# A change to a kernel

A Trainium2 kernel in Tile. Each change is traced through the code before it is run; then its result is given, and at the end why.

## The inputs

From the reference program:

~~~python
D_MODEL = 2048
BATCH = 1
SEQ = 256
DEPTH = 2
N_MIXERS = 3
ROPE_THETA = 500000.0
ROPE_FRACTION = 4
Q_BLOCK = 128
NORM_EPS = 1e-6
ADA_CHUNKS = 6
FFN_HIDDEN = -(-8 * D_MODEL // (3 * 256)) * 256
DA_HEADS = D_MODEL // 128
DA_QK_DIM = 64
DA_V_DIM = 2 * DA_QK_DIM
DA_Q_COLS = DA_HEADS * 2 * DA_QK_DIM
DA_IN = 2 * DA_Q_COLS + DA_HEADS * DA_V_DIM
SSD_INNER = 2 * D_MODEL
SSD_HEAD_DIM = 64
SSD_HEADS = SSD_INNER // SSD_HEAD_DIM
SSD_GROUPS = 8
SSD_HPG = SSD_HEADS // SSD_GROUPS
SSD_STATE = 128
SSD_CONV = 4
SSD_CHUNK = 128
SSD_CONV_DIM = SSD_INNER + 2 * SSD_GROUPS * SSD_STATE
SSD_IN = SSD_INNER + SSD_CONV_DIM + SSD_HEADS
SA_HEADS = D_MODEL // 128
SA_KV_HEADS = 4
SA_HEAD_DIM = 128
SA_REP = SA_HEADS // SA_KV_HEADS
IDX_HEADS = 16
IDX_DIM = 64
TOPK_MAX = 256
SA_IN = SA_HEADS * SA_HEAD_DIM + 2 * SA_KV_HEADS * SA_HEAD_DIM + IDX_HEADS * IDX_DIM + IDX_DIM + IDX_HEADS
kernel_name = 'hybrid_diffattn_ssd_dsa_block'
~~~

The reference program's inputs, by name, type and shape:

~~~text
x: float32 [1, 256, 2048]
c: float32 [1, 2048]
positions: int32 [1, 256]
norm1_g: float32 [2, 2048]
norm2_g: float32 [2, 2048]
ada_w: float32 [2, 2048, 12288]
ada_b: float32 [2, 12288]
ffn_w_gate_up: float32 [2, 2048, 11264]
ffn_w_down: float32 [2, 5632, 2048]
da_w_in: float32 [1, 2048, 6144]
da_w_out: float32 [1, 2048, 2048]
da_q_norm_g: float32 [1, 64]
da_k_norm_g: float32 [1, 64]
da_lambda_q1: float32 [1, 64]
da_lambda_k1: float32 [1, 64]
da_lambda_q2: float32 [1, 64]
da_lambda_k2: float32 [1, 64]
da_subln_g: float32 [1, 128]
ssd_w_in: float32 [1, 2048, 10304]
ssd_conv_w: float32 [1, 4, 6144]
ssd_conv_b: float32 [1, 6144]
ssd_dt_bias: float32 [1, 64]
ssd_a_log: float32 [1, 64]
ssd_d_skip: float32 [1, 64]
ssd_norm_g: float32 [1, 4096]
ssd_w_out: float32 [1, 4096, 2048]
sa_w_in: float32 [0, 2048, 4176]
sa_w_out: float32 [0, 2048, 2048]
sa_q_norm_g: float32 [0, 128]
sa_k_norm_g: float32 [0, 128]
sa_idx_k_norm_g: float32 [0, 64]
~~~

## The kernel

This version passes the check below. Parts that the changes do not touch are left out, as marked.

~~~python
import math
from collections import deque
from contextlib import ExitStack
import concourse.bass as bass
import concourse.tile as tile
from concourse import mybir
from concourse.bass_isa import ReduceOp
from concourse.masks import make_identity
from concourse._compat import with_exitstack
F32 = mybir.dt.float32
F32R = mybir.dt.float32r
BF16 = mybir.dt.bfloat16
I32 = mybir.dt.int32
AF = mybir.ActivationFunctionType
ALU = mybir.AluOpType
AX = mybir.AxisListType
PSUM = bass.MemoryType.PSUM
D = 2048
T = 256
F = 5632
EPS = 1e-6
NEG = -1.0e30
INV_FREQ = [1.0, 0.1939227432012558, 0.03760603070259094, 0.007292664609849453,
            0.0014142135623842478, 0.00027424818836152554, 5.3182957344688475e-05,
            1.0313385246263351e-05]
LAMBDA_INIT = 0.8 - 0.6 * math.exp(-0.3 * 0)
RAW_BUFS = 7
W_BUFS = 4
RIPE = 1
PACE = 2
N_EARLY = 8
EPI = 2
METER = 2000.0
def two_pi_parts():
    r = 2.0 * math.pi
    c1 = math.floor(r * 512.0) / 512.0
    r -= c1
    c2 = math.floor(r * 2.0 ** 21) / 2.0 ** 21
    r -= c2
    c3 = math.floor(r * 2.0 ** 33) / 2.0 ** 33
    return c1, c2, c3, r - c3
@with_exitstack
def block_kernel(ctx: ExitStack, tc: tile.TileContext, x, c, positions, norm1_g, norm2_g, ada_w, ada_b,
# ... lines 44 to 49 left out
        def __init__(self, engine, key, cost):
            self.engine, self.key, self.cost = engine, key, cost
        def __getattr__(self, name):
            fn = getattr(self.engine, name)
            def issue(dst, *a, **k):
                load[self.key] += self.cost(dst, a, k)
                return fn(dst, *a, **k)
            return issue
    def columns(ap):
        n = 1
        for d in ap.shape[1:]:
            n *= d
        return n
    pe = Metered(pe, "pe", lambda d, a, k: columns(d) * (0.42 if a and a[0].dtype == F32R else 0.84) + 3)
    dve = Metered(dve, "dve", lambda d, a, k: columns(d) * 1.04 + 65)
    const = ctx.enter_context(tc.tile_pool(name="const", bufs=1))
    rawp = ctx.enter_context(tc.tile_pool(name="rawp", bufs=RAW_BUFS))
    wp = ctx.enter_context(tc.tile_pool(name="wp", bufs=W_BUFS))
    actp = ctx.enter_context(tc.tile_pool(name="actp", bufs=8))
    rowp = ctx.enter_context(tc.tile_pool(name="rowp", bufs=1))
    t2 = ctx.enter_context(tc.tile_pool(name="t2", bufs=4))
    sm = ctx.enter_context(tc.tile_pool(name="sm", bufs=16))
    psum = ctx.enter_context(tc.tile_pool(name="psum", bufs=4, space=PSUM))
    ctx.enter_context(tc.manual_schedule())
    def bank(tag):
        return psum.tile([128, 512], F32, tag=tag, name=tag, bufs={"mm": 4, "wk": 3, "po": 1}[tag])
    def tmp(name="tmp"):
        return t2.tile([128, 512], F32, tag="t2", name=name)
    def small(n, name="sm"):
        return sm.tile([128, 8], F32, tag="sm", name=name)[:, :n]
    def bcast(ap1, n):
        return bass.AP(tensor=ap1.tensor, offset=ap1.offset, ap=[[0, 128], [1, n]])
    fifo = deque()
    lagging = []
    waiting = {"u": 0, "a": 0}
    limit = {"u": W_BUFS, "a": 4}
    jobs = deque()
    ripe = deque()
    ada = {"rate": 0.0, "acc": 0.0}
    free = {"wk": 3, "po": 1, "epi": EPI, "e0": 3, "e1": 1, "on": 1}
    def take(what, n=1):
        while free[what] < n:
            yield
        free[what] -= n
    def give(what, n=1):
        free[what] += n
    active = []
    pending = deque()
    gap = {"n": 0}
    hurry = []
    def step_all():
        for g in list(active):
            if next(g, StopIteration) is StopIteration:
                active.remove(g)
        gap["n"] -= 1
        if pending and gap["n"] <= 0 and pending[0][0]():
            _, g, n = pending.popleft()
            gap["n"] = n
            if next(g, StopIteration) is not StopIteration:
                active.append(g)
    def room():
        if not ada.get("metered"):
            return True
        if max(load["dve"] + 1200.0 * len(ripe), load["dma"]) > load["pe"] + ada["metered"]:
            return False
        return True
    def tick():
        while ripe and ripe[0][0] <= 0:
            ripe.popleft()[1]()
        for r in ripe:
            r[0] -= 1
        ada["acc"] = min(ada["acc"] + ada["rate"], 4.0)
        for k in ("dve", "dma"):
            load[k] = max(load[k], load["pe"] - 4000.0)
        while ada["acc"] >= 1.0 and jobs and room():
            jobs.popleft()()
            ada["acc"] -= 1.0
        if not jobs:
            ada["acc"] = 0.0
        step_all()
    def flush_jobs():
        while jobs or ripe:
            while ripe:
                ripe.popleft()[1]()
            if jobs:
                jobs.popleft()()
    def flush_steps():
        while active or pending:
            step_all()
    def step_until(gen):
        while gen in active:
            step_all()
    def pop():
        kind, fn = fifo.popleft()
        if kind == "c":
            fn()
            return
        if waiting["u"] <= 1:
            low_parts()
        done = fn()
        waiting[kind] -= 1 if done is None else done
        if kind == "u":
            tick()
    def flush():
        low_parts()
        while fifo:
            pop()
    def call(fn):
        fifo.append(("c", fn))
    def split_unit(w, row, col, n, p=wp):
        raw = rawp.tile([128, 2, 512], F32, tag="raw", name="raw")
        load["dma"] += 1460.0
        sp.dma_start(raw[:, :, :n], w[row:row + 256, col:col + n].rearrange("(a p) n -> p a n", p=128))
        wh = p.tile([128, 2, 512], F32R, tag="wh", name="wh", bufs=W_BUFS)
        wl = p.tile([128, 2, 512], F32R, tag="wl", name="wl", bufs=W_BUFS)
        act.copy(wh[:, :, :n], raw[:, :, :n])
        low_parts()
        lagging.append(lambda: dve.tensor_tensor(wl[:, :, :n], raw[:, :, :n], wh[:, :, :n].bitcast(F32),
                                                 op=ALU.subtract))
        return wh, wl
    def low_parts():
        while lagging:
            lagging.pop(0)()
    def push_unit(w, row, col, n, mm):
        while waiting["u"] >= limit["u"]:
            pop()
        u = split_unit(w, row, col, n)
        waiting["u"] += 1
        fifo.append(("u", lambda: mm(u)))
    def push_raw(w, row, col, fn):
        while waiting["a"] >= limit["a"]:
            pop()
        raw = rawp.tile([128, 2, 512], F32, tag="raw", name="raw")
        load["dma"] += 1460.0
        sp.dma_start(raw, w[row:row + 256, col:col + 512].rearrange("(a p) n -> p a n", p=128))
        waiting["a"] += 1
        fifo.append(("a", lambda: fn(raw)))
    def products(ps, hl, half, w, n, first, last):
        h, l = hl
        wh, wl = w
        for a in range(2):
            k = 2 * half + a
            pe.matmul(ps[:, :n], h[:, k, :], wh[:, a, :n], start=first and a == 0, stop=False)
            pe.matmul(ps[:, :n], h[:, k, :], wl[:, a, :n], start=False, stop=False)
            pe.matmul(ps[:, :n], l[:, k, :], wh[:, a, :n], start=False, stop=last and a == 1)
    class Banks:
        def __init__(self, tags=("mm", "mm")):
            self.tags = tags
            self.b = None
        def __call__(self):
            if self.b is None:
                self.b = [bank(t) for t in self.tags]
            return self.b
    tail = []
    def push_k4(bk, hq, w, row, col, n, first, last, keep=False, between=None):
        def run(u, half):
            def block(b):
                products(bk()[b], hq()[b], half, u, n, first and half == 0, last and half == 1)
            if keep:
                tail.append(block)
                return 0
            for b in range(2):
                block(b)
                if hurry and b == 0:
                    step_all()
            return 1
        for half in range(2):
            push_unit(w, row + half * 256, col, n, lambda u, half=half: run(u, half))
            if between and half == 0:
                between()
        if keep:
            low_parts()
    def split_act(src):
        h = actp.tile([128, 4, 128], F32R, tag="ah", name="ah")
        l = actp.tile([128, 4, 128], F32R, tag="al", name="al")
        act.copy(h, src)
        dve.tensor_tensor(l, src, h.bitcast(F32), op=ALU.subtract)
        return h, l
    ident = const.tile([128, 128], F32, name="ident")
    make_identity(nc, ident)
    class Columns:
        def __init__(self, groups):
            self.groups = groups
            self.st = rawp.tile([128, 8, 128], F32, tag="raw", name="stage")
            for i, (_, aps) in enumerate(groups):
                r = 0
                for a in aps:
                    pool.dma_start(self.st[r:r + a.shape[0], i, :], a)
                    r += a.shape[0]
        def finish(self, i):
            t = self.groups[i][0]
            n = t.shape[1]
            ps = bank("wk")
            pe.transpose(ps[:, :n], self.st[:n, i, :], ident[:n, :n])
            dve.tensor_copy(t, ps[:, :n])
    gcols = const.tile([128, 65], F32, name="gcols")
    bias_cols = [const.tile([128, 64], F32, name=f"bias{l}") for l in range(2)]
    bias_rows = ada_b.rearrange("l (v k p) -> l v k p", v=6, p=128)
    crows = rowp.tile([16, 128], F32, tag="acc", name="crows", bufs=2)
# ... lines 249 to 256 left out
    cT = const.tile([128, 16], F32, name="cT")
    act.activation(cT, ps[:, :16], AF.Silu)
    xt = [const.tile([128, D], F32, name=f"x_{b}") for b in range(2)]
    xq = [[xt[b][:, q * 512:(q + 1) * 512] for q in range(4)] for b in range(2)]
    ones = const.tile([128, 1], F32, name="ones")
    pool.memset(ones, 1.0)
    neghalf = const.tile([128, 16], F32, name="neghalf")
    pool.memset(neghalf, -0.5)
    c32 = const.tile([128, 1], F32, name="c32")
# ... lines 266 to 269 left out
    subc = const.tile([128, 1], F32, name="subc")
    def rstd_of(ss, n, count, name):
        v = small(n, name)
        pool.tensor_scalar(v, ss, 1.0 / count, EPS, op0=ALU.mult, op1=ALU.add)
        pool.tensor_tensor(v, v, neghalf[:, :n], op=ALU.pow)
        return v
    ssq = [[const.tile([128, 4], F32, name=f"ssq_{l}_{b}") for b in range(2)] for l in range(2)]
    def square_sum(src, dst):
        j = tmp("junk")
        act.activation(j, src, AF.Square, accum_out=dst)
    mods = {}
    def ada_job(layer, vec, finish, gate=False):
        st = {}
        last = 16 if gate else 15
        def unit(hf, k):
            def run():
                col = vec * D + hf * 1024
                raw = rawp.tile([128, 2, 512], F32, tag="raw", name="raw")
                rv = raw.rearrange("p a n -> p (a n)")
                load["dma"] += 1460.0
                if k == 16:
                    sp.dma_start(rv, bcast(ada_b[layer, col:col + 1024], 1024))
                else:
                    sp.dma_start(rv, ada_w[layer, k * 128:(k + 1) * 128, col:col + 1024])
                def use():
                    if k == 0:
                        st["acc"] = rowp.tile([128, 1024], F32, tag="acc", name="acc", bufs=2)
                        dve.tensor_scalar(st["acc"], rv, cT[:, 0:1], None, op0=ALU.mult)
                    else:
                        acc = st["acc"]
                        dve.scalar_tensor_tensor(acc, rv, 1.0 / 128.0 if k == 16 else cT[:, k:k + 1], acc,
                                                 op0=ALU.mult, op1=ALU.add)
                    if k == last:
                        acc = st["acc"]
                        ripe.append([1, lambda: finish(acc, hf)])
                ripe.append([RIPE, use])
            return run
        for hf in range(2):
            for k in range(last + 1):
                jobs.append(unit(hf, k))
    def to_cols(acc, finish):
        def steps():
            yield from take("wk")
            ps = bank("wk")
            for k in range(8):
                pe.matmul(ps[:, k:k + 1], acc[:, k * 128:(k + 1) * 128], ones, start=True, stop=True)
            yield
            finish(ps[:, :8])
            give("wk")
        active.append(steps())
    def fin_shift(key, bias):
        t = mods["T", key] = const.tile([128, 16], F32, name=f"sh{key}")
        def f(acc, hf):
            sl = slice(8 * hf, 8 * hf + 8)
            to_cols(acc, lambda ps: dve.tensor_tensor(t[:, sl], ps, bias[:, sl], op=ALU.add))
        return f
    def fin_scale(key, bias, g):
        t = mods["S", key] = const.tile([128, 16], F32, name=f"sc{key}")
        def f(acc, hf):
            sl = slice(8 * hf, 8 * hf + 8)
            def finish(ps):
                dve.tensor_tensor(t[:, sl], ps, bias[:, sl], op=ALU.add)
                dve.scalar_tensor_tensor(t[:, sl], t[:, sl], 1.0, g[:, sl], op0=ALU.add, op1=ALU.mult)
            to_cols(acc, finish)
        return f
    def fin_gate(key):
        def f(acc, hf):
            if hf == 0:
                mods["G", key] = rowp.tile([128, D], F32, tag="gate", name="gate")
            for i in range(2):
                o = hf * 1024 + i * 512
                pool.partition_all_reduce(mods["G", key][:, o:o + 512], acc[:, i * 512:(i + 1) * 512], 128,
                                          ReduceOp.add)
        return f
    class Norm:
        def __init__(self, par, S, Tm):
            self.par, self.S, self.Tm = par, S, Tm
            self.ps, self.r = {}, {}
            self.h = {q: [None, None] for q in range(4)}
        def rstd(self, b):
            s = small(1, "ssum")
            dve.tensor_reduce(s, ssq[self.par][b], axis=AX.X, op=ALU.add)
            self.r[b] = rstd_of(s, 1, D, "rstd")
        def scaled(self, b, q, on_dve=False):
            xn = tmp("xn")
            if on_dve:
                dve.tensor_scalar(xn, xq[b][q], self.r[b], None, op0=ALU.mult)
            else:
                act.mul(xn, xq[b][q], self.r[b])
            return xn
        def transposes(self, b, q, xn, tag="wk"):
            ps = bank(tag)
            for i in range(4):
                pe.transpose(ps[:, i * 128:(i + 1) * 128], xn[:, i * 128:(i + 1) * 128], ident)
            self.ps[b, q] = ps
        def finish(self, b, q, on_act=False, later=False):
            ps = self.ps.pop((b, q))
            hm = tmp("hm")
            h = actp.tile([128, 4, 128], F32R, tag="ah", name="ah")
            l = actp.tile([128, 4, 128], F32R, tag="al", name="al")
            hm3 = hm.rearrange("p (k t) -> p k t", k=4)
            for a in range(2):
                for i in (2 * a, 2 * a + 1):
                    k = 4 * q + i
                    o, p = hm3[:, i, :], ps[:, i * 128:(i + 1) * 128]
                    if on_act:
                        act.activation(o, p, AF.Identity, bias=self.Tm[:, k:k + 1], scale=self.S[:, k:k + 1])
                    else:
                        dve.tensor_scalar(o, p, self.S[:, k:k + 1], self.Tm[:, k:k + 1],
                                          op0=ALU.mult, op1=ALU.add)
            for a in range(2):
                k2 = slice(2 * a, 2 * a + 2)
                act.copy(h[:, k2, :], hm3[:, k2, :])
            self.h[q][b] = (h, l)
            def low():
                for a in range(2):
                    k2 = slice(2 * a, 2 * a + 2)
                    dve.tensor_tensor(l[:, k2, :], hm3[:, k2, :], h[:, k2, :].bitcast(F32), op=ALU.subtract)
            if later:
                return low
            low()
        def push(self, w, col, n, bk, after=None):
            for q in range(4):
                push_k4(bk, lambda q=q: self.h[q], w, q * 512, col, n, q == 0, q == 3)
                if after and q == 1:
                    call(after)
    def ahead_unit(end, i):
        w, col, n = end["next"]
        end.setdefault("xs", []).append(split_unit(w, i * 256, col, n, end["xp"]))
    def cross(end, norm, w, col, n, bk, leave):
        resid, xs = end["resid"], end["xs"]
        def first(b, q, halves=(0, 1)):
            for i in halves:
                products(bk()[b], norm.h[q][b], i, xs[2 * q + i], n, q == 0 and i == 0, False)
        flush()
        for t in tail:
            t(0)
        resid(0)
        norm.rstd(0)
        xn0, xn1 = norm.scaled(0, 0, True), norm.scaled(0, 1)
        for t in tail[:-1]:
            t(1)
        norm.transposes(0, 0, xn0)
        norm.transposes(0, 1, xn1)
        tail[-1](1)
        waiting["u"] -= len(tail)
        tail.clear()
        norm.finish(0, 0)
        low = norm.finish(0, 1, True, True)
        xn2 = norm.scaled(0, 2)
        resid(1)
        low()
        norm.rstd(1)
        xn = {}
        def scale():
            xn[0] = norm.scaled(1, 0, True)
            xn[1] = norm.scaled(1, 1)
        push_k4(bk, lambda: norm.h[2], w, 1024, col, n, False, False, between=scale)
        first(0, 0)
        norm.transposes(0, 2, xn2)
        first(0, 1, (0,))
        norm.transposes(1, 0, xn[0])
        norm.transposes(1, 1, xn[1], "po")
        first(0, 1, (1,))
        norm.finish(1, 0)
        low = norm.finish(1, 1, True, True)
        low2 = norm.finish(0, 2, False, True)
        low()
        low2()
        low_parts()
        xn2 = norm.scaled(1, 2)
        xn3 = norm.scaled(0, 3)
        first(1, 0)
        first(1, 1, (0,))
        norm.transposes(1, 2, xn2)
        first(1, 1, (1,))
        leave()
        norm.finish(1, 2, True)
        norm.transposes(0, 3, xn3)
        push_k4(bk, lambda: norm.h[3], w, 1536, col, n, False, True,
                between=lambda: norm.transposes(1, 3, norm.scaled(1, 3), "po"))
        norm.finish(0, 3)
        low_parts()
        norm.finish(1, 3, True)
    def residual(ps, b, ch, gate, par, final=False):
        t = tmp("res")
        dve.tensor_tensor(t, ps, gate[:, ch * 512:(ch + 1) * 512], op=ALU.mult)
        dve.tensor_tensor(xq[b][ch], xq[b][ch], t, op=ALU.add)
        if final:
            q = sp if ch == 3 else pool
            q.dma_start(out[0, b * 128:(b + 1) * 128, ch * 512:(ch + 1) * 512], xq[b][ch])
        else:
            square_sum(xq[b][ch], ssq[par][b][:, ch:ch + 1])
    def residuals(bk, ch, key, par, final=False, blocks=(0, 1)):
        for b in blocks:
            residual(bk()[b], b, ch, mods["G", key], par, final)
    ph = ExitStack()
    dc = ph.enter_context(tc.tile_pool(name="dc", bufs=1))
    op_ = ph.enter_context(tc.tile_pool(name="op", bufs=8))
    pha = ExitStack()
    dp = pha.enter_context(tc.tile_pool(name="dp", bufs=1))
    cT32 = dp.tile([128, 512], F32, tag="on", name="cT32", bufs=1).rearrange("p (k m) -> p k m", m=32)
    dve.tensor_copy(cT32, cT[:, :, None].to_broadcast([128, 16, 32]))
    posi = dc.tile([128, 2], I32, name="posi")
    pool.dma_start(posi, positions.rearrange("o (b t) -> t (o b)", t=128))
    gbs, gcol = {}, {}
    for nm, g in (("q", q_g), ("k", k_g)):
        gbs[nm] = dc.tile([128, 16], F32, name=f"gb{nm}")
        pool.dma_start(gbs[nm], bcast(g[0], 16))
        gcol[nm] = dc.tile([128, 1], F32, name=f"gc{nm}")
        for cc in range(2):
            pool.dma_start(gcol[nm][64 * cc:64 * cc + 64, :], g[0].rearrange("(d o) -> d o", o=1))
    lv = cols0.st[:, 4:6, :].rearrange("p a (i d) -> p (a i) d", d=64)
    for i, v in enumerate((lq1, lk1, lq2, lk2)):
        pool.dma_start(lv[:, i, :], bcast(v[0], 64))
    ls = dc.tile([128, 2], F32, name="ls")
    def rotary_tables():
        posf = dc.tile([128, 2], F32, name="posf")
        dve.tensor_copy(posf, posi)
        ang = dc.tile([128, 2, 8], F32, name="ang")
        for i in range(8):
            dve.tensor_scalar(ang[:, :, i], posf, INV_FREQ[i], None, op0=ALU.mult)
        lm = tmp("lm")[:, :128].rearrange("p (i d) -> p i d", i=2)
        dve.tensor_tensor(lm, lv[:, 0:4:2, :], lv[:, 1:4:2, :], op=ALU.mult)
        dve.tensor_reduce(ls, lm, axis=AX.X, op=ALU.add)
        yield
        parts = two_pi_parts()
        trig = []
        for name, off in (("sin", 0.0), ("cos", 0.25)):
            t = dc.tile([128, 2, 8], F32, name=name)
            kk = dc.tile([128, 2, 8], F32, name=name + "k")
            kh = dc.tile([128, 2, 8], F32, name=name + "h")
            dve.tensor_scalar(kk, ang, 1.0 / (2.0 * math.pi), off, op0=ALU.mult, op1=ALU.add)
            dve.tensor_scalar(kk, kk, 1.5 * 2.0 ** 23, None, op0=ALU.add)
            dve.tensor_scalar(kk, kk, -1.5 * 2.0 ** 23, None, op0=ALU.add)
            dve.tensor_scalar(kh, kk, 1.5 * 2.0 ** 35, None, op0=ALU.add)
            dve.tensor_scalar(kh, kh, -1.5 * 2.0 ** 35, None, op0=ALU.add)
            dve.tensor_tensor(kk, kk, kh, op=ALU.subtract)
            yield
            src = ang
            for p in parts[:3]:
                dve.scalar_tensor_tensor(t, kh, -p, src, op0=ALU.mult, op1=ALU.add)
                dve.scalar_tensor_tensor(t, kk, -p, t, op0=ALU.mult, op1=ALU.add)
                src = t
            dve.tensor_tensor(kk, kk, kh, op=ALU.add)
            dve.scalar_tensor_tensor(t, kk, -parts[3], t, op0=ALU.mult, op1=ALU.add)
            if off:
                dve.tensor_scalar(t, t, math.pi / 2, None, op0=ALU.add)
# ... lines 518 to 527 left out
        for nm, sc in (("q", 0.125), ("k", 1.0)):
            gb, gc = gbs[nm], gcol[nm]
            A = dc.tile([128, 2, 16], F32, name=f"A{nm}")
            Bt = dc.tile([128, 2, 16], F32, name=f"B{nm}")
# ... lines 532 to 545 left out
    nlam = dc.tile([128, 1], F32, name="nlam")
    negm = dc.tile([128, 128], BF16, name="negm")
# ... lines 548 to 550 left out
    identb = dc.tile([128, 128], BF16, name="identb")
    dve.tensor_copy(identb, ident)
    S0 = const.tile([128, 16], F32, name="S0")
    T0 = const.tile([128, 16], F32, name="T0")
    norm_a = Norm(0, S0, T0)
    hT = norm_a.h
    def push_mods(q, item):
        sl = slice(4 * q, 4 * q + 4)
        for vec in range(2):
            st = {}
            def use(raw, u, st=st, vec=vec):
                if u == 0:
                    st["ps"] = bank(("po", "wk")[vec])
                for a in range(2):
                    k = 2 * u + a
                    g = k % 4
                    pe.matmul(st["ps"][32 * g:32 * g + 32, :], cT32[:, k, :], raw[:, a, :], start=(k < 4),
                              stop=(k >= 12), tile_position=(0, 32 * g), skip_group_check=True)
                if u == 7:
                    st["sb"] = tmp("adasb")
                    act.copy(st["sb"], st["ps"])
            def finish(st=st, vec=vec):
                ps2 = bank("wk")
                for i in range(4):
                    pe.matmul(ps2[:, i:i + 1], st["sb"][:, i * 128:(i + 1) * 128], c32, start=True, stop=True)
                t = S0 if vec else T0
                dve.tensor_tensor(t[:, sl], ps2[:, :4], b_cols[0, vec][:, sl], op=ALU.add)
                if vec:
                    dve.scalar_tensor_tensor(t[:, sl], t[:, sl], 1.0, n1c[0][:, sl], op0=ALU.add, op1=ALU.mult)
# ... lines 580 to 595 left out
    def epilogue(nm, dst, n, src):
# ... lines 597 to 617 left out
        for b in range(2):
            rt = dp.tile([128, 8, 16], F32, tag="rt", name="rt", bufs=2)
# ... lines 620 to 641 left out
    def complete(n, src, in_psum):
        hg, i = keys[n]
        nm = ("q", "k", "v")[i]
        def ahead():
            return hg >= 2 and (begun, ended)[i == 2][hg - 2] < 3
        if in_psum:
            while ahead():
                step_all()
            if i < 2:
                tiles = []
                for b in range(2):
                    t = dp.tile([128, 512], F32, tag="qn", name="qn", bufs=2)
# ... lines 654 to 656 left out
        def steps(src=src):
            while ahead():
                yield
            if i == 2:
                v = dp.tile([128, 2, 512], F32, tag="v", name="v", bufs=2)
                for b in range(2):
                    act.copy(v[:, b, :], src[b])
                ready[n] = v
            else:
                dst = dp.tile([128, 4, 256], F32, tag=f"{nm}T", name=f"{nm}T", bufs=2)
                yield from epilogue(nm, dst, n, src)
# ... lines 668 to 673 left out
    def attend(hg, qb, heads):
        qT, kT = ready[index[hg, 0]], ready[index[hg, 1]]
        begun[hg] += 1
        nk, nh = (qb + 1) * 128, len(heads)
        yield from take("wk", 2)
        sc = [bank("wk"), bank("wk")]
        s3 = [t.rearrange("p (h k) -> p h k", k=nk) for t in sc]
        for i, h in enumerate(heads):
            for cc in range(2):
                r = slice(64 * cc, 64 * cc + 64)
                o = s3[cc][:, i, :]
                pe.matmul(o, qT[r, h, qb * 128:(qb + 1) * 128], kT[r, h, :nk], start=True, stop=False)
                pe.matmul(o[:, nk - 128:], identb, negm, start=False, stop=True)
        yield from take("e0")
        yield from take("e1")
# ... lines 689 to 693 left out
        for cc in range(2):
            m, n = mx[:, 4 * cc:4 * cc + nh], sums[:, 4 * cc:4 * cc + nh]
            dve.tensor_reduce(m, s3[cc], axis=AX.X, op=ALU.max, negate=True)
            ex = dp.tile([128, 512], F32, tag=f"e{cc}", name=f"e{cc}", bufs=(3, 1)[cc])
            ex = ex.rearrange("p (h k) -> p h k", h=nh)
# ... lines 699 to 724 left out
        yield
        while index[hg, 2] not in ready:
            yield
        v = ready[index[hg, 2]]
        if heads[0] == 0:
            yield from take("po")
            pos[hg, qb] = bank("po")
        while (hg, qb) not in pos:
            yield
        po = pos[hg, qb]
        for i, h in enumerate(heads):
            for kb in range(qb + 1):
                pe.matmul(po[:, h * 128:(h + 1) * 128], a[:, i, kb * 128:(kb + 1) * 128],
                          v[:, kb, h * 128:(h + 1) * 128], start=(kb == 0), stop=(kb == qb))
        give("e0")
# ... lines 740 to 746 left out
        for h in range(4):
            hs = slice(h * 128, (h + 1) * 128)
            act.activation(sq[:, hs], po[:, hs], AF.Square, accum_out=ss[:, h:h + 1])
        on = dp.tile([128, 512], F32, tag="on", name="on", bufs=1)
        act.copy(on, po)
        give("po")
        yield
        pool.tensor_tensor(ss, ss, r0, op=ALU.mult)
# ... lines 755 to 770 left out
        oh = op_.tile([128, 4, 128], F32R, tag="oh", name="oh")
        ol = op_.tile([128, 4, 128], F32R, tag="ol", name="ol")
# ... lines 773 to 780 left out
    def push_early(n, q, half):
# ... lines 782 to 784 left out
        bk = part[n, "bk"]
        def run(u):
            for b in range(2):
                products(bk()[b], hT[q][b], half, u, 512, half == 0, half == 1)
        push_unit(wi, q * 512 + half * 256, i * D + hg * 512, 512, run)
        if half == 1:
            def collect():
                if q == 0:
                    tg = ("oh", "ol")[n % 2]
                    part[n] = [op_.tile([128, 4, 128], F32, tag=tg, name=f"part{tg}")
                               .rearrange("p a n -> p (a n)") for b in range(2)]
                for b in range(2):
                    if q == 0:
                        act.copy(part[n][b], bk()[b])
                    else:
                        dve.tensor_tensor(part[n][b], part[n][b], bk()[b], op=ALU.add)
                if q == 3:
                    complete(n, part[n], False)
            call(collect)
    ada_job(0, 3, fin_shift("f0", b_cols[0, 3]))
    ada_job(0, 4, fin_scale("f0", b_cols[0, 4], n2c[0]))
    ada_job(0, 2, fin_gate("m0"), gate=True)
    xns = {}
    e0s = [dp.tile([128, 512], F32, tag="e0", name="e0", bufs=3) for b in range(2)]
    e1s = [dp.tile([128, 512], F32, tag=t, name=t, bufs=n) for t, n in (("e0", 3), ("e1", 1))]
    vs = dp.tile([128, 2, 512], F32, tag="v", name="v", bufs=2)
# ... lines 811 to 815 left out
        elif i == 7:
            def small_columns():
                for k in range(3):
                    cols0.finish(k)
                dve.tensor_scalar(subc, gcols[:, 64:65], 1.0 - LAMBDA_INIT, None, op0=ALU.mult)
            call(small_columns)
        elif i in (6, 9):
            b = i // 9
            def squares():
                for q in range(4):
                    square_sum(xq[b][q], ssq[0][b][:, q:q + 1])
                norm_a.rstd(b)
            call(squares)
        elif i == 11:
            def normed():
                for q in range(4):
                    for b in range(2):
                        t = xns[b, q] = (tmp("xn") if q == 0 else (e0s, e1s, vs)[q - 1][b])
                        act.mul(t, xq[b][q], norm_a.r[b])
            call(normed)
    LAG = 7
    todo = deque()
    span = [0, 0]
    scale_finish = {}
    def item(i, q):
        if q == 0:
            first_item(i)
            return
        if i == (1 if q == 1 else 2):
            call(scale_finish[q - 1])
        if i == (2 if q == 1 else 4):
            call(lambda: [norm_a.finish(b, q - 1) for b in range(2)])
        p = 16 * (q - 1) + i
        if p == 3:
            flush()
        if p == 4 or i == LAG and q > 1:
            todo.extend((n, q - 1, half) for n in range(n_early) for half in range(2))
            span[:] = p, 16 * q + LAG - 1
        while todo and len(todo) * (span[1] - span[0]) > 2 * n_early * (span[1] - p):
            push_early(*todo.popleft())
    for q in range(4):
        if q == 1:
            call(lambda: active.append(rotary_tables()))
            call(lambda: ada.update(rate=2.0, metered=METER))
        scale_finish[q] = push_mods(q, lambda i, q=q: item(i, q))
    for k in range(len(todo)):
        if k == 2:
            call(scale_finish[3])
        elif k == 4:
            call(lambda: [norm_a.finish(b, 3) for b in range(2)])
        push_early(*todo.popleft())
    call(lambda: ada.update(rate=2.0))
    for n in range(n_early):
        for half in range(2):
            push_early(n, 3, half)
    for n in range(n_early, 12):
        hg, i = keys[n]
        bk = Banks()
        norm_a.push(wi, i * D + hg * 512, 512, bk)
        call(lambda n=n, bk=bk: complete(n, bk(), True))
    wo = da_out[0]
    call(lambda: hurry.append(1))
    bks = [Banks(t) for t in (("mm", "mm"), ("mm", "mm"), ("wk", "wk"), ("wk", "po"))]
    for ch in (0, 1):
        for g in range(3):
            push_k4(bks[ch], lambda g=g: oT[g], wo, g * 512, ch * 512, 512, g == 0, False)
    call(flush_steps)
    call(lambda: (hurry.clear(), ada.update(rate=1.0, metered=0)))
    for ch in (0, 1):
        push_k4(bks[ch], lambda: oT[3], wo, 3 * 512, ch * 512, 512, False, True)
    end = {"next": (ffn_gu[0], 0, 512)}
    for ch in (2, 3):
        for g in range(4):
            if (ch, g) == (3, 0):
                pha.close()
                phx = ExitStack()
                end["xp"] = phx.enter_context(tc.tile_pool(name="xp0", bufs=1))
            if ch == 3:
                ahead_unit(end, g)
            push_k4(bks[ch], lambda g=g: oT[g], wo, g * 512, ch * 512, 512, g == 0, g == 3, ch == 3 and g >= 2)
            if (ch, g) == (2, 3):
                call(flush_jobs)
            if (ch, g) in ((2, 3), (3, 0), (3, 1)):
                call(lambda i={3: 0, 0: 1, 1: 2}[g]: residuals(bks[i], i, "m0", 1))
    def leave_da():
        phx.close()
        ph.close()
    def dump(end):
        flush()
        for b in range(2):
            for t in tail:
                t(b)
            end["resid"](b)
        end["leave"]()
        for b in range(2):
            sp.dma_start(out[0, b * 128:(b + 1) * 128, :], xt[b])
    end.update(resid=lambda b: residuals(bks[3], 3, "m0", 1, blocks=(b,)), leave=leave_da)
    if upto == "da":
        dump(end)
        return
    def ffn(layer, end, first_jobs, final):
        key = f"f{layer}"
        st = {}
        top, low = ExitStack(), ExitStack()
        wgu, wdn = ffn_gu[layer], ffn_dn[layer]
        norm = Norm(1, mods["S", key], mods["T", key])
        def enter():
            end["leave"]()
            if layer == 0:
                ssd_consts()
            st["low"] = low.enter_context(tc.tile_pool(name=f"low{layer}", bufs=1))
            st["top"] = top.enter_context(tc.tile_pool(name=f"top{layer}", bufs=1))
            first_jobs()
            ada.update(rate=len(jobs) / 164, metered=0)
        aT = []
        def gate_done(bk, sg):
            for b in range(2):
                s = tmp("sg")
                act.activation(s, bk()[b], AF.Silu)
                sg.append(s)
        def up_done(j, bk, sg):
            for b in range(2):
                dve.tensor_tensor(sg[b], sg[b], bk()[b], op=ALU.mult)
            def rest():
                yield
                at = []
                for b in range(2):
                    ps = bank("wk")
                    for i in range(4):
                        pe.transpose(ps[:, i * 128:(i + 1) * 128], sg[b][:, i * 128:(i + 1) * 128], ident)
                    t = st["top" if j < 6 else "low"].tile([128, 4, 128], F32, name=f"aT_{j}_{b}")
                    act.copy(t, ps.rearrange("p (k t) -> p k t", k=4))
                    at.append(t)
                aT.append(at)
            active.append(rest())
        hl = {}
        def split(j):
            hl[j] = [split_act(aT[j][b]) for b in range(2)]
        for j in range(11):
            sg = []
            bk = Banks()
            if j == 0:
                cross(end, norm, wgu, 0, 512, bk, enter)
            else:
                norm.push(wgu, j * 512, 512, bk)
            call(lambda bk=bk, sg=sg: gate_done(bk, sg))
            bk = Banks()
            norm.push(wgu, F + j * 512, 512, bk, (lambda: split(0)) if j == 10 else None)
            call(lambda j=j, bk=bk, sg=sg: up_done(j, bk, sg))
            if layer == 0 and j in (2, 4):
                call(ssd_load if j == 2 else ssd_finish)
        nxt = {"next": (ssd_in[0], 9856, 448)}
        def down():
            flush_jobs()
            ada_job(layer, 5, fin_gate(key), gate=True)
            ada["rate"] = 34 / 72
        def free_top():
            top.close()
            if not final:
                phx = ExitStack()
                nxt["xp"] = phx.enter_context(tc.tile_pool(name=f"xp{layer + 1}", bufs=1))
                nxt["leave"] = lambda: (phx.close(), low.close())
        call(down)
        bks = [Banks(t) for t in (("mm", "mm"), ("mm", "mm"), ("wk", "wk"), ("wk", "po"))]
        order = [(j, ch) for j in range(9) for ch in range(4)]
        order += [(j, ch) for j in (9, 10) for ch in range(3)] + [(9, 3), (10, 3)]
        for j, ch in order:
            if (j, ch) == (0, 2):
                call(flush_steps)
            if not final and (j, ch) in ((9, 0), (9, 1), (9, 2), (10, 0)):
                ahead_unit(nxt, ch if j == 9 else 3)
            push_k4(bks[ch], lambda j=j: hl[j], wdn, j * 512, ch * 512, 512, j == 0, j == 10, j >= 9 and ch == 3)
            if ch == 0 and j < 10:
                call(lambda j=j: split(j + 1))
            if (j, ch) == (6, 0):
                call(free_top)
            if j == 10 and ch < 3:
                if ch == 0:
                    call(flush_jobs)
                call(lambda ch=ch: residuals(bks[ch], ch, key, 0, final))
        nxt["resid"] = lambda b: residuals(bks[3], 3, key, 0, final, blocks=(b,))
        if final:
            flush()
# ... lines 999 to 1004 left out
    H = {}
    def ssd_consts():
        const2 = ctx.enter_context(tc.tile_pool(name="const2", bufs=1))
        for nm, n in (("cw0", 96), ("cw1", 96), ("cb", 80), ("dsk", 64), ("aneg", 64), ("dtb", 64)):
            H[nm] = const2.tile([128, n], F32, name=nm)
    def ssd_load():
        cwv = conv_w[0].rearrange("w (k p) -> (w k) p", p=128)
        H["cols"] = Columns([(H["cw0"], [cwv[0:96]]), (H["cw1"], [cwv[96:192]]),
                             (H["cb"], [conv_b[0].rearrange("(k p) -> k p", p=128),
                                        ssd_ng[0].rearrange("(k p) -> k p", p=128)])])
        for nm, v in (("dsk", d_skip), ("aneg", a_log), ("dtb", dt_bias)):
            act.dma_start(H[nm], bcast(v[0], 64))
    def ssd_finish():
        for i in range(3):
            H["cols"].finish(i)
        act.activation(H["aneg"], H["aneg"], AF.Exp)
        dve.tensor_scalar(H["aneg"], H["aneg"], -1.0, None, op0=ALU.mult)
    def jobs0():
        ada_job(1, 0, fin_shift("m1", b_cols[1, 0]))
        ada_job(1, 1, fin_scale("m1", b_cols[1, 1], n1c[1]))
        ada_job(1, 3, fin_shift("f1", b_cols[1, 3]))
    end = ffn(0, end, jobs0, False)
    if upto == "ffn0":
        dump(end)
        return
    ph, phd, phb, phq = [ExitStack() for _ in range(4)]
    S = {}
    norm = Norm(0, mods["S", "m1"], mods["T", "m1"])
    acd = tc.dram_tile([64, 256], F32, name="acd")
    ada_f1 = fin_scale("f1", b_cols[1, 4], n2c[1])
    def enter():
        end["leave"]()
        S["y0"] = ph.enter_context(tc.tile_pool(name="y0", bufs=1))
        sd = phd.enter_context(tc.tile_pool(name="sd", bufs=1, side="right"))
        S["cb"] = sd.tile([128, 8, 384], F32, name="cb")
        for nm in ("dt", "acum"):
            S[nm] = sd.tile([128, 2, 64], F32, name=nm)
        for nm in ("toend", "eac1"):
            S[nm] = sd.tile([128, 64], F32, name=nm)
        S["gp"] = phd.enter_context(tc.tile_pool(name="gp", bufs=1, side="right"))
        bp = S["bp"] = phb.enter_context(tc.tile_pool(name="bp", bufs=1, side="right"))
        S["all1"] = bp.tile([128, 128], F32, name="all1")
        pool.memset(S["all1"], 1.0)
        tri = S["tri"] = bp.tile([128, 128], F32, name="tri")
# ... lines 1049 to 1051 left out
        S["bc"] = bp.tile([128, 16, 256], F32, name="bc")
        ada_job(1, 4, ada_f1)
        ada_job(1, 2, fin_gate("m1"), gate=True)
        ada["rate"] = len(jobs) / 180
    def tap(j, ct):
        t = H[f"cw{j // 2}"]
        i = (j % 2) * 48 + ct
        return t[:, i:i + 1]
    def conv_tiles(banks, n, dst, cts):
# ... lines 1061 to 1063 left out
        def transposes(p):
            ps = bank("wk")
            for i in range(min(2, n - p)):
                for b in range(2):
                    pe.transpose(ps[:, i * 256 + b * 128:i * 256 + (b + 1) * 128],
                                 dst[:, p + i, b * 128:(b + 1) * 128], ident)
            return ps
# ... lines 1071 to 1073 left out
        for k in range(n):
            src, d, ct = ps[:, (k % 2) * 256:(k % 2) * 256 + 256], dst[:, k, :], cts + k
            act.activation(d, src, AF.Identity, bias=H["cb"][:, ct:ct + 1], scale=tap(3, ct))
            for j in range(3):
                m = 3 - j
                dve.scalar_tensor_tensor(d[:, m:], src[:, :256 - m], tap(j, ct), d[:, m:],
                                         op0=ALU.mult, op1=ALU.add)
            if k % 2 or k == n - 1:
                give("wk")
            if k % 2 and k < n - 1:
# ... lines 1084 to 1088 left out
    def start(gen):
        if next(gen, StopIteration) is not StopIteration:
            active.append(gen)
        return gen
    def step_sizes(ps):
        bp, dt, acum = S["bp"], S["dt"], S["acum"]
        xr, e, z, z2, s = [bp.tile([128, 2, 64], F32, name=f"dt_{i}") for i in range(5)]
# ... lines 1096 to 1120 left out
        for b in range(2):
            pe.matmul(ps[:, b * 64:(b + 1) * 64], S["tri"], z[:, b, :], start=True, stop=True)
        pe.matmul(ps[:, 128:192], S["all1"], z[:, 0, :], start=True, stop=True)
        yield
        dve.tensor_copy(acum, ps[:, 0:128].rearrange("p (b h) -> p b h", b=2))
# ... lines 1126 to 1135 left out
        at = bp.tile([64, 256], F32, name="at")
# ... lines 1137 to 1140 left out
    def state_products():
        bc, cb, tri = S["bc"], S["cb"], S["tri"]
        for g in range(8):
            yield from take("wk")
            ps = bank("wk")
            pe.matmul(ps[:, 0:256], bc[:, g, 0:128], bc[:, 8 + g, :], start=True, stop=True)
            pe.matmul(ps[:, 256:384], bc[:, g, 128:256], bc[:, 8 + g, 128:256], start=True, stop=True)
            if g % 2:
                yield
# ... lines 1150 to 1155 left out
        S["y1"] = ph.enter_context(tc.tile_pool(name="y1", bufs=1))
        S["gq"] = phq.enter_context(tc.tile_pool(name="gq", bufs=1, side="right"))
        load_decay(0)
        yield
    def hb(ap):
        return ap[:, :, None].to_broadcast([128, 8, 64])
    def h3(ap):
        return ap.rearrange("p (h d) -> p h d", d=64)
    def x_steps(g, banks):
        gp, h0 = S["gp"], 8 * g
        xc = gp.tile([128, 4, 256], F32, tag="xc", name="xc")
        yield from conv_tiles(banks, 4, xc, 4 * g)
        for b in range(2):
# ... lines 1169 to 1173 left out
            if b == 0:
                while g and ("done", g - 1) not in S:
                    yield
                xdt = S["xdt", g] = gp.tile([128, 2, 512], F32, tag="xdt", name="xdt")
                xsd = S["xsd", g] = gp.tile([128, 2, 512], F32, tag="xsd", name="xsd")
# ... lines 1179 to 1181 left out
    def load_decay(g):
        abc = S["abc", g] = S["gq"].tile([128, 8, 256], F32, tag="abc", name="abc")
        sp.dma_start(abc, bass.AP(tensor=acd.tensor, offset=acd.offset + 8 * g * 256,
                                  ap=[[0, 128], [256, 8], [1, 256]]))
    def y_steps(g, banks):
        h0 = 8 * g
        while ("abc", g) not in S:
            yield
        sz = S["gq"].tile([128, 2, 512], F32, tag="sz", name="sz")
# ... lines 1191 to 1201 left out
        def masked(b):
            cbd = cb[:, g, 0:128] if b == 0 else cb[:, g, 256:384]
            dve.tensor_tensor(dec[b], dec[b], cbd[:, None, :].to_broadcast([128, 8, 128]), op=ALU.mult)
        def intra(b):
            py = bank("wk")
            for h in range(8):
                pe.matmul(py[:, h * 64:(h + 1) * 64], dec[b][:, h, :], xdt[:, b, h * 64:(h + 1) * 64],
                          start=True, stop=True)
            return py
        act.activation(dec[0], dec[0], AF.Exp, scale=-1.0)
# ... lines 1212 to 1216 left out
        yield
        while xg[g] in active:
            yield
        xdt, xsd = S["xdt", g], S["xsd", g]
# ... lines 1221 to 1230 left out
        yield
        yield from take("po")
        pi = bank("po")
        pe.matmul(pi, cb[:, g, 128:256], xe, start=True, stop=True)
        dve.tensor_tensor(y[0], y[0], sz[:, 0, :], op=ALU.mult)
        dve.tensor_tensor(y[1], py1, y[1], op=ALU.add)
# ... lines 1237 to 1242 left out
        dve.tensor_tensor(y[1], y[1], yi, op=ALU.add)
        give("po")
        yield
        if g < 7:
# ... lines 1247 to 1254 left out
        yT = S["yT", g] = S["y0" if g < 4 else "y1"].tile([128, 2, 4, 128], F32, name=f"yT{g}")
        for b in range(2):
# ... lines 1257 to 1260 left out
            if b:
                S["done", g] = True
            yield
            dve.tensor_tensor(yT[:, b], ps.rearrange("p (k t) -> p k t", k=4),
# ... lines 1265 to 1270 left out
    wi = ssd_in[0]
    for col, n in ((9856, 448), (8192, 512), (8704, 384), (9088, 384), (9472, 384)):
        bk = Banks()
        if n == 448:
            cross(end, norm, wi, col, n, bk, enter)
        else:
            norm.push(wi, col, n, bk)
        def take_bc(bk=bk, n=n, col=col):
            nt = 3 if n == 448 else n // 128
            t0 = (col - 8192) // 128
            gens = [conv_tiles(bk(), nt, S["bc"][:, t0:t0 + nt, :], 32 + t0)]
            if n == 448:
                gens.append(step_sizes(bk()))
            if col == 9472:
                last = gens[0]
                def then():
                    yield from last
                    yield from state_products()
# ... lines 1289 to 1293 left out
    def split(cp, g):
        if g == 7 and cp == 0:
            flush_steps()
        hl[cp, g] = [split_act(S["yT", g][:, b]) for b in range(2)]
    for g in range(8):
        bk = Banks()
        norm.push(wi, 4096 + g * 512, 512, bk)
        def take_x(g=g, bk=bk):
            if g:
                step_until(xg[g - 1])
            xg[g] = start(x_steps(g, bk()))
        call(take_x)
        bk = Banks()
        norm.push(wi, g * 512, 512, bk, (lambda: split(0, 0)) if g == 7 else None)
        def take_z(g=g, bk=bk):
            yg[g] = start(y_steps(g, bk()))
# ... lines 1310 to 1312 left out
    def free_work():
        phq.close()
        phd.close()
        phx = ExitStack()
        nxt["xp"] = phx.enter_context(tc.tile_pool(name="xp_s", bufs=1))
        nxt["leave"] = lambda: (phx.close(), ph.close())
    order = [(g, ch) for g in range(8) for ch in (0, 1)] + [(g, ch) for g in range(6) for ch in (2, 3)]
    order += [(6, 2), (7, 2), (6, 3), (7, 3)]
    bks = [Banks(t) for t in (("mm", "mm"), ("mm", "mm"), ("wk", "wk"), ("wk", "po"))]
    seen = []
    for g, ch in order:
# ... lines 1324 to 1329 left out
    for g, ch in order:
# ... lines 1331 to 1336 left out
        if g >= 4 and g < 6 and ch >= 2:
            ahead_unit(nxt, 2 * (g - 4) + ch - 2)
        push_k4(bks[ch], lambda cp=cp, g=g: hl[cp, g], wo, g * 512, ch * 512, 512, g == 0, g == 7, g >= 6 and ch == 3)
        if g == 7 and ch < 3:
            if ch == 0:
                call(flush_jobs)
            call(lambda ch=ch: residuals(bks[ch], ch, "m1", 1))
    nxt["resid"] = lambda b: residuals(bks[3], 3, "m1", 1, blocks=(b,))
    end = nxt
    if upto == "ssd":
        dump(end)
        return
    ffn(1, end, lambda: None, True)
_INS = ['x', 'c', 'positions', 'norm1_g', 'norm2_g', 'ada_w', 'ada_b', 'ffn_w_gate_up', 'ffn_w_down',
        'da_w_in', 'da_w_out', 'da_q_norm_g', 'da_k_norm_g', 'da_lambda_q1', 'da_lambda_k1',
        'da_lambda_q2', 'da_lambda_k2', 'da_subln_g', 'ssd_w_in', 'ssd_conv_w', 'ssd_conv_b',
        'ssd_dt_bias', 'ssd_a_log', 'ssd_d_skip', 'ssd_norm_g', 'ssd_w_out']
def kernel(**inputs):
    import numpy as _np
    import concourse.bacc as _bacc
    from concourse.bass_utils import run_bass_kernel_spmd as _run
    nc = _bacc.Bacc("TRN2", target_bir_lowering=False, num_devices=1)
    arrays, args = {}, []
    for name in _INS:
        a = _np.ascontiguousarray(inputs[name])
        arrays[f"in_{name}"] = a
        args.append(nc.dram_tensor(f"in_{name}", a.shape, mybir.dt.from_np(a.dtype), kind="ExternalInput").ap())
    o = nc.dram_tensor("out_0", (1, T, D), F32, kind="ExternalOutput").ap()
# ... lines 1365 to 1369 left out
~~~

## The check

Each version is built for the chip and then run in the instruction-level simulator with its race detector on. The run must end, and the outputs must be finite and agree with the reference within bounds. A version can fail by a data race, a semaphore race, a deadlock, NaN or inf, wrong values, a read of memory that it has not written, or a refusal by the build. The simulator fills memory that was never written with NaN and refuses most reads of bytes that still belong to an earlier tile. Tile gives a tile its slot at its first write; tiles of one tag take their slots in the order in which the code first writes them, while other ready work may be reordered; a deadlock over slots is found when the kernel is built.

## Change 1, to the kernel above

~~~diff
--- before.py
+++ after.py
@@ -127,12 +127,13 @@
         if not jobs:
             ada["acc"] = 0.0
         step_all()
-    def flush_jobs():
-        while jobs or ripe:
+    def flush_jobs(left=0):
+        while len(jobs) > left:
+            jobs.popleft()()
             while ripe:
                 ripe.popleft()[1]()
-            if jobs:
-                jobs.popleft()()
+        while ripe:
+            ripe.popleft()[1]()
     def flush_steps():
         while active or pending:
             step_all()
@@ -426,8 +427,8 @@
             xn[1] = norm.scaled(1, 1)
         push_k4(bk, lambda: norm.h[2], w, 1024, col, n, False, False, between=scale)
         first(0, 0)
+        first(0, 1, (0,))
         norm.transposes(0, 2, xn2)
-        first(0, 1, (0,))
         norm.transposes(1, 0, xn[0])
         norm.transposes(1, 1, xn[1], "po")
         first(0, 1, (1,))
@@ -438,16 +439,16 @@
         low2()
         low_parts()
         xn2 = norm.scaled(1, 2)
-        xn3 = norm.scaled(0, 3)
+        xn3 = [norm.scaled(b, 3) for b in range(2)]
         first(1, 0)
         first(1, 1, (0,))
         norm.transposes(1, 2, xn2)
         first(1, 1, (1,))
         leave()
         norm.finish(1, 2, True)
-        norm.transposes(0, 3, xn3)
-        push_k4(bk, lambda: norm.h[3], w, 1536, col, n, False, True,
-                between=lambda: norm.transposes(1, 3, norm.scaled(1, 3), "po"))
+        norm.transposes(0, 3, xn3[0])
+        norm.transposes(1, 3, xn3[1], "po")
+        push_k4(bk, lambda: norm.h[3], w, 1536, col, n, False, True)
         norm.finish(0, 3)
         low_parts()
         norm.finish(1, 3, True)
@@ -880,7 +881,7 @@
         for g in range(3):
             push_k4(bks[ch], lambda g=g: oT[g], wo, g * 512, ch * 512, 512, g == 0, False)
     call(flush_steps)
-    call(lambda: (hurry.clear(), ada.update(rate=1.0, metered=0)))
+    call(lambda: hurry.clear())
     for ch in (0, 1):
         push_k4(bks[ch], lambda: oT[3], wo, 3 * 512, ch * 512, 512, False, True)
     end = {"next": (ffn_gu[0], 0, 512)}
@@ -893,10 +894,10 @@
             if ch == 3:
                 ahead_unit(end, g)
             push_k4(bks[ch], lambda g=g: oT[g], wo, g * 512, ch * 512, 512, g == 0, g == 3, ch == 3 and g >= 2)
-            if (ch, g) == (2, 3):
-                call(flush_jobs)
-            if (ch, g) in ((2, 3), (3, 0), (3, 1)):
-                call(lambda i={3: 0, 0: 1, 1: 2}[g]: residuals(bks[i], i, "m0", 1))
+            if (ch, g) in ((2, 2), (3, 0)):
+                call(lambda left=17 * (3 - ch): flush_jobs(left))
+            if (ch, g) in ((2, 2), (2, 3), (3, 1)):
+                call(lambda i={2: 0, 3: 1, 1: 2}[g]: residuals(bks[i], i, "m0", 1))
     def leave_da():
         phx.close()
         ph.close()
~~~

### Trace

1. Hunks in diff order.
- `flush_jobs(left=0)`: pops a job, then drains `ripe`, until `left` jobs remain, then drains `ripe` again. Touches tag `raw` (7 slots), `acc` (2), `gate`.
- `cross`: `first(0, 1, (0,))` now precedes `transposes(0, 2)`. Touches the PE queue, `mm` and `wk`.
- `cross`: `scaled(1, 3)` moves ahead of `leave()`, and its transpose into `po` comes before the `push_k4`. Touches tag `t2` (4 slots), `wk`, `po`.
- `ada.update(rate=1.0, metered=0)` is removed, so rate 2.0 and `METER` stay.
- Output projection: flushes after (2,2) with 17 left and after (3,0) with 0 left. Residuals 0, 1, 2 come after (2,2), (2,3), (3,1).

2. Does 17 cut the job list at the right place? `ada_job(0,3)` and `(0,4)` each push 2*16 = 32 jobs, and the gate pushes 2*17 = 34, last in the deque. With `left=17*(3-2)=17`, exactly gate half 1 remains. The popped job with `k == 16` appends `use` to `ripe`. `use` appends `finish`, and `while ripe` drains both. So `fin_gate` with `hf == 0` has written columns 0:1024 of `mods["G","m0"]`. If ticks had already brought the deque below 17, only `ripe` is drained, and half 0 is complete all the same. The default argument binds `left` at definition, so there is no late binding.

3. Does each residual have its gate columns and a finished bank?
- The map `{2: 0, 3: 1, 1: 2}[g]` gives (2,2)→0, (2,3)→1, (3,1)→2.
- Residuals 0 and 1 read gate columns 0:512 and 512:1024, which are half 0.
- Residual 2 reads 1024:1536, written by half 1. The (3,0) flush has left = 0 and precedes (3,1) in `fifo`.
- Banks 0 and 1 got their last product from `oT[3]` before ch 2 began. Bank pair 2 closes at (2,3) with `g == 3`, before (3,1).
- Residual 3 runs in `cross`, after everything.

The half-1 all-reduce writes columns disjoint from those that residuals 0 and 1 read. It is the same tile, so an overlap would be tracked anyway.

4. Could the new loop order starve `raw`? Formerly `ripe` was drained first; now one job's DMA is issued first. With `acc` capped at 4 and rate 2, `ripe` can hold about 6 entries, plus one raw in `lagging` and the new one: 8 against 7 slots. The new SP DMA would then wait for the oldest `use`. That `use` is a DVE instruction reading a raw whose DMA is already earlier on SP, and it is emitted immediately after. It does not depend on the waiting DMA, so the wait ends. For `left=0` callers the set of jobs and the order of `use` calls are unchanged.

5. Can a flush tie up `acc` against `to_cols`? `to_cols` only appends a generator, and its PE reads of `acc` come at a later tick. Suppose the flush still has both scale halves to do. Accumulators s0 and s1 fill the two slots, and the gate's first DVE write waits for s0's PE matmuls. Those are emitted in the tick after (2,3) half 0. The products before them need `wl` of that unit. The call at (2,2) is popped while later units are already pushed (`limit["u"]` is 4), and each `split_unit` runs `low_parts()` for its predecessor, so that `wl` is already ahead on DVE. The matmuls for s0 need a `wk` bank: two belong to pair 2 and the third is free, since pair 3 is first written at (3,0). So s0 proceeds. The s1 matmuls wait for s0's `finish` on DVE. That follows the gate half and residual 0, neither of which needs s1. Two ticks of (2,3) emit matmuls and finishes before pair 3 asks for a bank. This order closes.

6. A worse backlog would need shift half 1 still unrun at that call, meaning fewer than 32 jobs done. Does losing `rate=1.0, metered=0` bring that about? One unit adds 12 matmuls of about 218 ns, 2616 in all, to `load["pe"]`, against 1460 of DMA. That leaves roughly 0.8 job per unit. From the last q-pass to (2,2) there are 16 + 32 + 12 + 4 + 6 = 70 units, plus what runs from q = 1 on. Even at a reduced DVE allowance this exceeds 32 well before the call. The epilogue's exact DVE cost is left out; the estimate has wide margin. `enter` later resets `metered=0`, and flushes ignore `room()`, so no job is stranded.

7. PE reorder in `cross`: does `first(0, 1, (0,))` have its operands? It reads `norm.h[1][0]`, set by `finish(0, 1, True, True)`, whose `low()` is emitted after `resid(1)`, above. It also reads `xs[2]`, made by `ahead_unit`. `bk()` was opened by `first(0, 0)` with start true, and this call has `first=False` on block 0's bank in the same group. The order of accumulation within the bank is unchanged.

8. `t2`, four slots, order of first writes: xn(1,0), xn(1,1), hm(1,0), hm(1,1), hm(0,2), xn(1,2), xn(0,3), xn(1,3), hm(1,2), hm(0,3), hm(1,3).
- xn(1,3) needs hm(1,1) back. Its readers are `act.copy` and `low()`, both emitted earlier.
- hm(1,2) is written by ACT while xn(0,3) and xn(1,3) are held. It takes hm(0,2)'s slot, released by the earlier copy and `low2()`.
- hm(0,3) takes xn(1,2)'s slot after `transposes(1, 2)`.
- hm(1,3) takes xn(0,3)'s slot after its PE transpose, already emitted.

At most four are live and none waits on later work. `scaled(1, 3)` reads `xq[1][3]` and `r[1]`, written by `resid(1)` and `norm.rstd(1)`, both before it. `t2` is not one of the pools that `leave` visibly closes.

9. PSUM in `cross`. `transposes(1, 3, ..., "po")` needs (1,1)'s `po` bank back. Its reader `finish(1, 1, True, True)` is emitted well before, so the single slot is free. For `wk`, (0,3) follows (1,2), with (0,2) and (1,0) already read by their finishes. Moving (0,2) behind a product leaves the `wk` order intact. The Trainium skill's PSUM page warns that one bank must not be touched by two engines at once. Here each transpose has its own tile, and the finish depends on it through the tile. In the removed `between`, no other action rode along. The following `push_k4` raises `waiting["u"]` from 2 to 4 and pops nothing.

10. Used again in the SSD and in `ffn(1)`, `cross` meets `enter` bodies partly left out. The printed lines use `sd`, `gp`, `bp` and jobs, and touch neither `t2` nor `po`. The moved transpose precedes only the weight push.

11. Weighing: no fault was found. The riskiest new access is residual 0 and 1 reading the gate before its second half exists. It is closed by `while len(jobs) > left` with 17 equal to one gate half and the final `while ripe`. Next is the third `xn` held in `t2`, closed by `low2()` before it. The remaining doubt is a slot cycle from a larger job backlog at the early flush. The forecast is that the version passes.

Verdict before the run: it passes the check (chance of passing: 86 in 100).

### Result

The version passed the check.

## Why change 1 passed

A near version read memory that it had not written, or went out of bounds:

~~~text
RuntimeError: Attempt to read data for sbuf tensor gate_4228 (id: 773) accessed memory that's uninitialized
~~~

From that version to this one:

~~~diff
--- before.py
+++ after.py
@@ -895,5 +895,5 @@
                 ahead_unit(end, g)
             push_k4(bks[ch], lambda g=g: oT[g], wo, g * 512, ch * 512, 512, g == 0, g == 3, ch == 3 and g >= 2)
-            if (ch, g) in ((2, 1), (2, 3)):
+            if (ch, g) in ((2, 2), (3, 0)):
                 call(lambda left=17 * (3 - ch): flush_jobs(left))
             if (ch, g) in ((2, 2), (2, 3), (3, 1)):
~~~

The weak place is residual 2, called after (3,1). It reads `gate[:, ch * 512:(ch + 1) * 512]` with `ch` 2, columns 1024 to 1535. Only `fin_gate` with `hf` 1 writes them, after the last 17 gate jobs.

The change splits the flush: `flush_jobs(left)` after (2,2) with 17\*(3-2) = 17 left, then after (3,0) with 17\*(3-3) = 0 left. The second call empties `jobs`, and its `while ripe` loops run `use` and then `finish`, so both all-reduces of half 1 are issued before residual 2. Residuals 0 and 1 need only half 0, which the first flush completes.

The near version placed the flushes at (2,1) and (2,3). Both have `ch` 2, so both were called with `left` 17 and no flush to zero came before (3,1). Only ticks could run the last gate half, and the message shows they had not finished it: a `gate` tensor was read uninitialized. Residual 2 is the likely reader, because half 0 was already complete when residuals 0 and 1 ran. The differing line `in ((2, 2), (3, 0))` is what makes `left` reach 0.

The rule comes from the code: every gate column must be written before `residual` reads it. The simulator pass settles nothing about timing on the chip.

The trace in hindsight. The forecast was right. Step 3 decided it: half 1 is written by the (3,0) flush with left = 0, which precedes (3,1) in `fifo`. Step 2 supplied the count of 17 and the drain of `ripe`. 

Step 11 ranked residuals 0 and 1 as the riskiest read, though the near version likely broke at residual 2, which step 3 had already closed.

The pass settles the slot doubts of steps 4, 5 and 8 for this build. The job backlog in step 6 rested on an estimate with the epilogue left out; the pass shows the build holds, but does not measure the backlog.

To carry over. When a full flush is split into partial ones whose remainder is computed from a loop index, evaluate that remainder at each call site and check that the call reaching zero comes before the first read of the last half.
